# A change to a kernel

A Trainium2 kernel in raw Bass. Each change is traced through the code before it is run; then its result is given, and at the end why.

## The inputs

From the reference program:

~~~python
D_MODEL = 1024
BATCH = 1
SEQ = 512
DEPTH = 2
N_HEADS = 16
HEAD_DIM = D_MODEL // N_HEADS
D_FF = -(-8 * D_MODEL // (3 * 256)) * 256
BLOCK_Q = 128
N_A = DEPTH // 2
N_B = DEPTH - N_A
EPS = 1e-6
kernel_name = "yoco_stickbreak_fox_adaln"
_drawn_inputs = setup_inputs
def setup_inputs(seed: int = 0) -> dict:
    key = jax.random.key(seed)
    ks = jax.random.split(key, 20)
    D, H, F, dh = D_MODEL, N_HEADS, D_FF, HEAD_DIM
    f32 = jnp.float32
    def w(k, shape, fan_in, mult=1.0):
        return jax.random.normal(k, shape, f32) * (mult * fan_in ** -0.5)
    def gain(k, shape):
        return 1.0 + 0.02 * jax.random.normal(k, shape, f32)
    return {
        "x": jax.random.normal(ks[0], (BATCH, SEQ, D), f32),
        "c": jax.random.normal(ks[1], (BATCH, D), f32),
        "ada_w": w(ks[2], (DEPTH, D, 6 * D), D, 0.5),
        "ada_b": 0.02 * jax.random.normal(ks[3], (DEPTH, 6 * D), f32),
        "norm_attn_g": gain(ks[4], (DEPTH, D)),
        "norm_ffn_g": gain(ks[5], (DEPTH, D)),
        "w_ffn_in": w(ks[6], (DEPTH, D, 2 * F), D),
        "w_ffn_down": w(ks[7], (DEPTH, F, D), F),
        "sb_w_qkv": w(ks[8], (N_A, D, 3 * D), D),
        "sb_w_o": w(ks[9], (N_A, D, D), D),
        "kv_ada_w": w(ks[10], (D, 2 * D), D, 0.5),
        "kv_ada_b": 0.02 * jax.random.normal(ks[11], (2 * D,), f32),
        "kv_norm_g": gain(ks[12], (D,)),
        "w_kvf": w(ks[13], (D, 2 * D + H), D),
        "b_f": jax.random.uniform(ks[14], (H,), f32, 1.0, 4.0),
        "k_norm_g": gain(ks[15], (dh,)),
        "fox_w_q": w(ks[16], (N_B, D, D), D),
        "q_norm_g": gain(ks[17], (N_B, dh)),
        "fox_w_o": w(ks[18], (N_B, D, D), D),
    }
def setup_inputs(seed=0):
    import zlib
    import numpy as np
    out = dict(_drawn_inputs(seed))
    spreads = {}
    factors = {'norm_attn_g': 8.0,
     'norm_ffn_g': 6.88,
     'kv_ada_b': 8.0,
     'kv_norm_g': 8.0,
     'k_norm_g': 8.0,
     'q_norm_g': 8.0}
    for name, (base, spread) in spreads.items():
        noise = np.random.default_rng([zlib.crc32(name.encode()), seed]).standard_normal(out[name].shape)
        drawn = base * np.exp(spread * noise) if base else spread * noise
        out[name] = __import__('jax').numpy.asarray(drawn.astype(out[name].dtype))
    for name, factor in factors.items():
        out[name] = (out[name] * factor).astype(out[name].dtype)
    return out
~~~

## The kernel

This version passes the check below. Parts that the changes do not touch are left out, as marked.

~~~python
from contextlib import ExitStack
import concourse.bass as bass
from concourse import mybir
F32 = mybir.dt.float32
F32R = mybir.dt.float32r
ACT = mybir.ActivationFunctionType
ALU = mybir.AluOpType
AX = mybir.AxisListType
P = 128
SLOTS = 3
EPS = 1e-6
NEG = -(2.0 ** 100)
EXP_LN_SET = 6
N_CONSTS = 20
def after(eng, sem, n):
    if not isinstance(n, int) or n > 0:
        eng.wait_ge(sem, n)
def build(nc, x, c, ada_w, ada_b, norm_attn_g, norm_ffn_g, w_ffn_in, w_ffn_down, sb_w_qkv, sb_w_o,
          kv_ada_w, kv_ada_b, kv_norm_g, w_kvf, b_f, k_norm_g, fox_w_q, q_norm_g, fox_w_o, out):
    _, S, D = x.shape
    FF = w_ffn_down.shape[1]
    H = b_f.shape[0]
    DH = D // H
    KT = D // P
    FT = FF // P
    TB = S // P
    NP = H // 2
    SPAN = [S - P * i for i in range(TB)]
    OFF = [sum(SPAN[:i]) for i in range(TB)]
    PK = sum(SPAN)
    AT = [slice(o, o + n) for o, n in zip(OFF, SPAN)]
    HB = 4
    U_O, U_F, U_D, U_L = 3 * NP, 3 * NP + KT, 3 * NP + KT + 2 * FT, 3 * NP + KT + 2 * FT + 3 * KT
    CH = 512
    M_SHA, M_SCA, M_GA, M_SHF, M_SCF, M_GF = [KT * i for i in range(6)]
    M_KVSH, M_KVSC, M_L1 = 6 * KT, 7 * KT, 8 * KT
    NM = 14 * KT
    G_ATT, G_FFN, G_KV, G_C, G_K, G_Q, G_BF = 0, 2 * KT, 4 * KT, 5 * KT, 6 * KT, 6 * KT + 1, 6 * KT + 2
    NG = 6 * KT + 3
    ADA_F = 4 + NP + 2
    ADA_D = ADA_F + FT // 3
    ADA_N = NM // (CH // P)
    assert ADA_D + KT - 1 == ADA_N
    HBASE = [0, KT, 2 * KT, 4 * KT]
    with ExitStack() as ctx:
        def sem(name):
            return ctx.enter_context(nc.semaphore(name))
        def sb(scope, name, shape, dt=F32):
            return scope.enter_context(nc.sbuf_tensor(name, shape, dt))
        bank = [ctx.enter_context(nc.psum_tensor(f"bank{i}", [P, 512], F32)) for i in range(8)]
        PA, PB = bank[0], bank[1]
        OB = bank[2:4]
        Z = bank[4:8]
        MIX_BANK = [PA, PB, Z[2], Z[0], Z[1], Z[2], Z[0], Z[1]]
        xT = sb(ctx, "xT", [P, KT, S])
# ... lines 56 to 60 left out
        sq = sb(ctx, "sq", [P, 2, S])
        tmp = sb(ctx, "tmp", [P, 2, S])
        rstd = sb(ctx, "rstd", [P, S])
        ident = sb(ctx, "ident", [P, P])
        ones = sb(ctx, "ones", [P, P])
# ... lines 66 to 73 left out
        mods = sb(ctx, "mods", [P, NM])
        mod_bias = sb(ctx, "mod_bias", [P, NM])
        gains = sb(ctx, "gains", [P, NG])
        amod = sb(ctx, "amod", [P, 5, KT])
        cact = sb(ctx, "cact", [P, 2, KT])
        epsc = sb(ctx, "epsc", [P, 1])
        stat = sb(ctx, "stat", [P, 4, 4])
        fcum_dram = nc.dram_tensor("fcum_scratch", [2, H, S], F32, kind="Internal").ap()
        l0 = ExitStack()
        ada = sb(l0, "ada", [P, 4, 2, CH])
        acc = sb(l0, "acc", [P, CH])
        start_scope = ExitStack()
        x_nat = sb(start_scope, "x_nat", [P, TB, D])
        rows1 = sb(start_scope, "rows1", [P, P])
        rows2 = sb(start_scope, "rows2", [P, P])
        start_scope.close()
        a0 = ExitStack()
        att = [dict(), dict()]
        def attention_buffers(scope, l):
            b = att[l]
            b["o_hi"] = sb(scope, f"o_hi{l}", [P, NP, S], F32R)
            b["o_lo"] = sb(scope, f"o_lo{l}", [P, NP, S], F32R)
            for n in "qkv":
                b[n + "_hi"] = sb(scope, f"{n}_hi{l}", [P, 2, S], F32R)
                b[n + "_lo"] = sb(scope, f"{n}_lo{l}", [P, 2, S], F32R)
            b["p_hi"] = sb(scope, f"p_hi{l}", [P, PK], F32R)
            b["p_lo"] = sb(scope, f"p_lo{l}", [P, PK], F32R)
# ... lines 101 to 128 left out
        f1.close()
        e1 = ExitStack()
        out_nat = sb(e1, "out_nat", [P, 2, D])
        e1.close()
        raw_in = [sem(f"raw_in{i}") for i in range(SLOTS)]
        ada_in = [sem(f"ada_in{i}") for i in range(4)]
        x_in, rows_in, wf_in, fcum_out = (sem(n) for n in ("x_in", "rows_in", "wf_in", "fcum_out"))
        out_done = [sem("out_done0"), sem("out_done1")]
        frow_in = [sem("frow_in0"), sem("frow_in1")]
        split_hi, split_lo, unit_used = sem("split_hi"), sem("split_lo"), sem("unit_used")
        consts, rows_zero, wf_zero = sem("consts"), sem("rows_zero"), sem("wf_zero")
        rows_T, cols_w, silu_c = sem("rows_T"), sem("cols_w"), sem("silu_c")
        x_T, x_ready = sem("x_T"), sem("x_ready")
        acc_step, mod_sum, mod_w, amod_w = sem("acc_step"), sem("mod_sum"), sem("mod_w"), sem("amod_w")
        sq_w, sq_acc, sq_sum, rs_ln, rs_w = sem("sq_w"), sem("sq_acc"), sem("sq_sum"), sem("rs_ln"), sem("rs_w")
# ... lines 144 to 156 left out
        y_T, y_w = sem("y_T"), sem("y_w")
        def ka(w):
            return w.rearrange("(k p) n -> p k n", p=P)
        WQKV = [(ka(sb_w_qkv[0]), ka(sb_w_qkv[0]), ka(sb_w_qkv[0])), (ka(fox_w_q[0]), ka(w_kvf), ka(w_kvf))]
        CQKV = [(0, D, 2 * D), (0, 0, D)]
        WO = [ka(sb_w_o[0]), ka(fox_w_o[0])]
        DSL = bass.ds
        block = ctx.enter_context(nc.Block())
        @block.sync
        def _(sp):
            def load(u, src, nk=8):
                b, e = u
                after(sp, split_lo, b - 2 + 3 * e)
                sp.dma_start(raw[:, b % SLOTS, 0:nk, :], src).then_inc(raw_in[b % SLOTS], 16)
            sp.wait_ge(rows_zero, 1)
            rows = [(rows1, 0, ada_b[0]), (rows1, 6 * KT, kv_ada_b), (rows1, 8 * KT, ada_b[1]),
                    (rows2, G_ATT, norm_attn_g[0]), (rows2, G_ATT + KT, norm_attn_g[1]),
                    (rows2, G_FFN, norm_ffn_g[0]), (rows2, G_FFN + KT, norm_ffn_g[1]),
                    (rows2, G_KV, kv_norm_g), (rows2, G_C, c[0])]
            for t, r, v in rows:
                n = v.shape[0] // P
                sp.dma_start(t[r:r + n, :], v.rearrange("(r q) -> r q", q=P)).then_inc(rows_in, 16)
            for i, g in ((0, k_norm_g), (1, q_norm_g[0])):
                for j in range(2):
                    sp.dma_start(rows2[G_K + i:G_K + i + 1, j * DH:(j + 1) * DH],
                                 g.rearrange("(r q) -> r q", r=1)).then_inc(rows_in, 16)
            sp.dma_start(rows2[G_BF:G_BF + 1, 0:H], b_f.rearrange("(r q) -> r q", r=1)).then_inc(rows_in, 16)
            sp.dma_start(x_nat[:, :, :], x[0].rearrange("(b p) d -> p b d", p=P)).then_inc(x_in, 16)
            for l in range(2):
                base = U_L * l
                def load_qkv(p, static):
                    for i, j in enumerate((1, 2, 0) if static and l else (0, 1, 2)):
                        u = (base + i, p)
                        load(u, WQKV[l][j][:, :, DSL(p * P + CQKV[l][j], P)] if not static else
                             WQKV[l][j][:, :, p * P + CQKV[l][j]:p * P + CQKV[l][j] + P])
                load_qkv(0, True)
                with sp.Fori(1, NP) as p:
                    load_qkv(p, False)
                for j in range(KT):
                    load((base + U_O + j, 0), WO[l][:, :, j * P:(j + 1) * P])
                w_in, w_dn = ka(w_ffn_in[l]), ka(w_ffn_down[l])
                load((base + U_F, 0), w_in[:, :, 0:P])
# ... lines 199 to 206 left out
            for b in range(TB):
                sp.wait_ge(y_w, 2 * (b + 1))
                sp.dma_start(out[0, b * P:(b + 1) * P, :], out_nat[:, b % 2, :]).then_inc(out_done[b % 2], 16)
            for s in range(2):
                sp.wait_ge(out_done[s], 16 * TB // 2)
        @block.gpsimd
        def _(pool):
            pool.memset(rows2[:, :], 0.0).then_inc(rows_zero, 1)
            pool.memset(ident[:, :], 0.0).then_inc(consts, 1)
            pool.memset(ones[:, :], 1.0).then_inc(consts, 1)
            pool.memset(headones[:, :], 0.0).then_inc(consts, 1)
            pool.memset(epsc[:, :], EPS).then_inc(consts, 1)
            pool.wait_ge(consts, 4)
            pool.affine_select(out=ident[:, :], in_=ident[:, :], compare_op=ALU.not_equal, fill=1.0,
                               base=0, pattern=[[-1, P]], channel_multiplier=1).then_inc(consts, 1)
            pool.wait_ge(consts, 5)
            pool.memset(headones[0:DH, 0:DH], 1.0).then_inc(consts, 1)
            pool.wait_ge(consts, 6)
            pool.memset(headones[DH:P, DH:P], 1.0).then_inc(consts, 1)
            pool.wait_ge(consts, 7)
            pool.tensor_copy(ident_r[:, :], ident[:, :]).then_inc(consts, 1)
            pool.tensor_copy(ones_r[:, :], ones[:, :]).then_inc(consts, 1)
            n = 9
            for dst, val, cmp, step in ((negones_r, -1.0, None, 0), (negtri_r, -1.0, ALU.is_ge, -1),
                                        (maskS_r, NEG, ALU.is_ge, -1), (maskF_r, NEG, ALU.is_gt, 1)):
                pool.memset(build_tmp[:, :], val).then_inc(consts, 1)
                n += 1
                pool.wait_ge(consts, n)
                if cmp is not None:
                    pool.affine_select(out=build_tmp[:, :], in_=build_tmp[:, :], compare_op=cmp, fill=0.0,
                                       base=0, pattern=[[step, P]], channel_multiplier=-step).then_inc(consts, 1)
                    n += 1
                    pool.wait_ge(consts, n)
                pool.tensor_copy(dst[:, :], build_tmp[:, :]).then_inc(consts, 1)
                n += 1
                pool.wait_ge(consts, n)
            assert n == N_CONSTS
            def load_ada(ch, w, col):
                wv = w.rearrange("(r k p) n -> r p k n", k=2, p=P)
                for r in range(4):
                    after(pool, acc_step, 8 * ch - 6 + 2 * r)
                    pool.dma_start(ada[:, r, :, :], wv[r][:, :, col]).then_inc(ada_in[r], 16)
            for ch in range(4):
                load_ada(ch, ada_w[0], slice(CH * ch, CH * ch + CH))
            with pool.Fori(4, 12) as ch:
                load_ada(ch, ada_w[0], DSL(ch * CH, CH))
            with pool.Fori(0, 4) as ch:
                load_ada(ch + 12, kv_ada_w, DSL(ch * CH, CH))
            with pool.Fori(0, 12) as ch:
                load_ada(ch + 16, ada_w[1], DSL(ch * CH, CH))
            pool.wait_ge(acc_step, 8 * ADA_N)
            pool.dma_start(wf_raw[:, :, :], ka(w_kvf)[:, :, 2 * D:2 * D + H]).then_inc(wf_in, 16)
            pool.memset(wf_hi[:, :, :].bitcast(F32), 0.0).then_inc(wf_zero, 1)
            pool.memset(wf_lo[:, :, :].bitcast(F32), 0.0).then_inc(wf_zero, 1)
# ... lines 261 to 264 left out
            def load_frow(s, p, static):
                for hb in range(2):
                    src = fcum_dram[:, 2 * p + hb, :] if static else \
                        fcum_dram[:, DSL(2 * p + hb, 1), :].rearrange("a b s -> a (b s)")
                    pool.dma_start(frow[32 * hb:32 * hb + 2, s, :].bitcast(F32), src).then_inc(frow_in[s], 16)
            load_frow(0, 0, True)
            load_frow(1, 1, True)
# ... lines 272 to 276 left out
        def _(pe):
            def mm(dst, w, m, start, stop):
                return nc.tensor.matmul(dst, w, m, start=start, stop=stop, skip_group_check=True)
            def passes(dst, wh, wl, xh, xl, start, stop):
                mm(dst, wh, xh, start, False)
                mm(dst, wh, xl, False, False)
                return mm(dst, wl, xh, False, stop)
            def unit(dst, u, xh, xl, nk=8, k0=0, start=True, stop=True, ready=None):
                b, e = u
                s = b % SLOTS
                after(pe, split_lo, b + 1 + 3 * e)
                for k in range(nk):
                    if ready:
                        ready(k0 + k)
                    last = passes(dst, w_hi[:, s, k, :], w_lo[:, s, k, :], xh[:, k0 + k, :], xl[:, k0 + k, :],
                                  start and k == 0, stop and k == nk - 1)
                last.then_inc(unit_used, 1)
            def together(units, ready):
                for _, u in units:
                    pe.wait_ge(split_lo, u + 1)
                for k in range(KT):
                    ready(k)
                    for dst, u in units:
                        last = passes(dst, w_hi[:, u % SLOTS, k, :], w_lo[:, u % SLOTS, k, :], h_hi[:, k, :],
                                      h_lo[:, k, :], k == 0, k == KT - 1)
                        if k == KT - 1:
                            last.then_inc(unit_used, 1)
            def modulation(ch, b):
                after(pe, acc_step, 8 * ch + 8)
                after(pe, mod_w, ch)
                for j in range(4):
                    last = mm(b[:, j:j + 1], acc[:, j * P:(j + 1) * P], ones[:, 0:1], j == 0, True)
                last.then_inc(mod_sum, 1)
            def sum_squares(n):
                pe.wait_ge(sq_acc, (KT - 2) * n)
                mm(PA[:, :], ones[:, :], tmp[:, 0, :], True, False)
                pe.wait_ge(sq_w, KT * (n + 1))
                mm(PA[:, :], ones[:, :], sq[:, 1, :], False, True).then_inc(sq_sum, 1)
            def scores(l, p, s, h, hb, first=False):
                b = att[l]
                r = slice(DH * hb, DH * hb + DH)
                G = 8 * p + 4 * hb
# ... lines 319 to 325 left out
                for i in range(HB):
                    if l == 0:
                        after(pe, phi_w, G + i - 3)
                        n = SPAN[i]
                        passes(Z[i][:, 0:n], b["k_hi"][r, s, i * P:(i + 1) * P], b["k_lo"][r, s, i * P:(i + 1) * P],
                               b["q_hi"][r, s, i * P:S], b["q_lo"][r, s, i * P:S], True, False)
                        mm(Z[i][:, 0:P], ident_r[:, :], maskS_r[:, :], False, True).then_inc(z_sum, 1)
                    else:
                        after(pe, plo_w, 8 * NP + G + i - 3)
# ... lines 335 to 337 left out
                        mm(Z[i][:, 0:n], ones_r[32 * hb:32 * hb + 2, :], frow[32 * hb:32 * hb + 2, s, 0:n], False, False)
                        mm(Z[i][:, n - P:n], ident_r[:, :], maskF_r[:, :], False, True).then_inc(z_sum, 1)
            def middle(l, p, hb):
                G = 8 * p + 4 * hb
# ... lines 342 to 359 left out
            def weigh(l, p, s, hb):
                b = att[l]
                G = 8 * p + 4 * hb
# ... lines 363 to 373 left out
            def project_q(l, p):
                after(pe, vT_w, NP * l + p)
                if l == 0:
                    after(pe, mod_w, p + 3)
                unit(PA[:, :], (U_L * l, p), h_hi, h_lo)
            def sum_q(l, p):
                if l == 1:
                    after(pe, qk_sq, 2 * p + 1)
                    after(pe, vlo_w, NP * l + p)
                    mm(PB[:, :], headones[:, :], sq[:, 0, :], True, True).then_inc(qk_sum, 1)
            def project_k(l, p):
                if l == 0:
                    after(pe, vlo_w, p)
                    unit(PB[:, :], (U_L * l + 1, p), h_hi, h_lo)
                else:
                    after(pe, qk_ln, 2 * p + 1)
                    unit(PB[:, :], (U_L * l + 1, p), hk_hi, hk_lo)
            def sum_k(l, p):
                if l == 1:
                    after(pe, qk_sq, 2 * p + 2)
                    after(pe, qk_n, 2 * p + 1)
                    mm(PA[:, :], headones[:, :], sq[:, 0, :], True, True).then_inc(qk_sum, 1)
            def project_v(l, p):
                if l == 0:
                    after(pe, qlo_w, p + 1)
                    unit(PA[:, :], (U_L * l + 2, p), h_hi, h_lo)
                else:
                    after(pe, qk_ln, 2 * p + 2)
                    unit(PA[:, :], (U_L * l + 2, p), hk_hi, hk_lo)
            def transpose_v(l, p, b=PB):
                after(pe, vT_w, NP * l + p + 1)
                if b is PB:
                    after(pe, qk_n if l else klo_w, 2 * p + 2 if l else p + 1)
                for i in range(TB):
                    last = nc.tensor.transpose(b[:, i * P:(i + 1) * P], sq[:, 1, i * P:(i + 1) * P], ident[:, :])
                last.then_inc(v_T, 1)
            def mix(l, t, k0, k1):
# ... lines 411 to 427 left out
                if k1 == KT:
                    last.then_inc(unit_used, 1)
            def step(l, p, s, h, first=False, last=False):
                scores(l, p, s, h, 0, first)
                if not first:
# ... lines 433 to 448 left out
                    project_v(l, p + 1)
                middle(l, p, 1)
                if not last:
                    transpose_v(l, p + 1)
                    if l == 0:
                        modulation(p + 4, PA)
            pe.wait_ge(consts, N_CONSTS)
            pe.wait_ge(rows_in, 16 * 14)
            nc.tensor.transpose(Z[0][:, 0:NM], rows1[0:NM, :], ident[0:NM, 0:NM]).then_inc(rows_T, 1)
            nc.tensor.transpose(Z[1][:, 0:NG], rows2[0:NG, :], ident[0:NG, 0:NG]).then_inc(rows_T, 1)
            pe.wait_ge(x_in, 16)
            for t in range(KT):
                after(pe, x_ready, t - 1)
                for b in range(TB):
                    last = nc.tensor.transpose(OB[t % 2][:, b * P:(b + 1) * P], x_nat[:, b, t * P:(t + 1) * P],
                                               ident[:, :])
                last.then_inc(x_T, 1)
            for t in range(KT):
                pe.wait_ge(sq_w, t + 1)
                mm(PA[:, :], ones[:, :], sq[:, t % 2, :], t == 0, t == KT - 1).then_inc(sq_sum, 1)
            for ch in range(4):
                modulation(ch, PB)
            for l in range(2):
                base = U_L * l
                hb0, hb1 = HBASE[2 * l], HBASE[2 * l + 1]
                if l == 0:
                    pe.wait_ge(mod_w, 4)
                    together([(PA[:, :], 0), (PB[:, :], 1)], lambda k: pe.wait_ge(hlo_w, k + 1))
                    project_v(0, 0)
                    transpose_v(0, 0)
                else:
                    pe.wait_ge(wfs_lo, 1)
                    pe.wait_ge(split_lo, base + 1)
                    pe.wait_ge(mod_w, ADA_N)
                    dst = ((OB[0], wf_hi, wf_lo), (PB, w_hi[:, base % SLOTS], w_lo[:, base % SLOTS]))
                    for k in range(KT):
# ... lines 485 to 491 left out
                    pe.wait_ge(qk_sq, 1)
                    mm(Z[0][:, :], headones[:, :], sq[:, 0, :], True, True).then_inc(qk_sum, 1)
                    transpose_v(1, 0, Z[3])
                    unit(PA[:, :], (base + 2, 0), h_hi, h_lo, ready=lambda k: pe.wait_ge(hlo_w, hb0 + KT + k + 1))
                    pe.wait_ge(qk_sq, 2)
                    mm(Z[1][:, :], headones[:, :], sq[:, 0, :], True, True).then_inc(qk_sum, 1)
                step(l, 0, 0, 0, first=True)
                with pe.Fori(0, NP // 2 - 1) as i:
# ... lines 500 to 515 left out
                def feed(u, e, r, free, ch=None):
                    after(pe, m_w, free)
                    unit(bank[2 + 2 * r][:, :], (u, e), h_hi, h_lo)
                    if ch is not None:
                        modulation(ch, PB)
                    unit(bank[3 + 2 * r][:, :], (u + 1, e), h_hi, h_lo)
                def feed3(i):
                    for r in range(3):
                        feed(base + U_F + 2 + 2 * r, 2 * i, r, FT * l + 3 * i + max(r - 1, 0),
                             ch=i + ADA_F if l == 0 and r == 2 else None)
# ... lines 526 to 531 left out
                def down(t, s, first=False):
                    if not first:
                        pe.wait_ge(x_ready, KT * (2 * l + 2) + t - 1)
                    for j, (k0, k1) in enumerate(((0, 8), (8, 16), (16, FT))):
                        if l == 0 and j == 1 and not first:
                            modulation(t + ADA_D - 1, PB)
                        unit(bank[2 + s][:, :], (base + U_D + j, t), m_hi, m_lo, k1 - k0, k0, j == 0, j == 2,
                             ready=(lambda k: pe.wait_ge(mlo_w, FT * l + k + 1)) if first else None)
# ... lines 540 to 555 left out
        def _(act):
            A = nc.scalar.activation
            def exp_ln_tables():
                act.add_instruction(mybir.InstLoadActFuncSet(name=nc.get_next_instruction_name(),
                                                             act_func_set_id=EXP_LN_SET, ins=[], outs=[]))
            def split(u):
                b, e = u
                s = b % SLOTS
                after(act, unit_used, b - 2 + 3 * e)
                after(act, raw_in[s], 16 * (b // SLOTS + 1 + e))
                nc.scalar.copy(w_hi[:, s, :, :], raw[:, s, :, :]).then_inc(split_hi, 1)
            def square(n, t, s):
                after(act, x_ready, KT * n + t + 1)
                if n == 0:
                    after(act, sq_sum, t - 1)
                elif not isinstance(t, int) or t > 2:
                    act.wait_ge(sq_acc, (KT - 2) * (n - 1) + t - 2)
                src = xT[:, t, :] if isinstance(t, int) else xT[:, DSL(t, 1), :].rearrange("q a s -> q (a s)")
                dst = tmp[:, 0, :] if n > 0 and isinstance(t, int) and t == 0 else sq[:, s, :]
                A(dst, src, ACT.Square).then_inc(sq_w, 1)
            def norm(n, between=None):
                act.wait_ge(sq_sum, KT + n)
                A(rstd[:, :], PA[:, :], ACT.Ln, bias=epsc[:, 0:1], scale=1.0 / D).then_inc(rs_ln, 1)
                act.wait_ge(rs_ln, n + 1)
                A(rstd[:, :], rstd[:, :], ACT.Exp, scale=-0.5).then_inc(rs_w, 1)
                sets = {0: [(M_SHA, h_hi)], 1: [(M_SHF, h_hi)], 2: [(M_KVSH, hk_hi), (M_L1 + M_SHA, h_hi)],
                        3: [(M_L1 + M_SHF, h_hi)]}[n]
                for m, (sh, hi) in enumerate(sets):
                    for t in range(KT):
                        act.wait_ge(ht_w, HBASE[n] + KT * m + t + 1)
                        A(hi[:, t, :], tmp[:, t % 2, :], ACT.Identity,
                          bias=mods[:, sh + t:sh + t + 1]).then_inc(hhi_w, 1)
                        if m == 1:
                            between(t)
            def chain(l, p, hb):
                G = 8 * p + 4 * hb
# ... lines 592 to 609 left out
            def soft_highs(l, p, hb):
                G = 8 * p + 4 * hb
                for i in range(HB if l == 0 else 0):
                    after(act, soft_w, G + i + 1)
                    after(act, r_sum, G + i - 3)
                    nc.scalar.copy(soft_hi[:, AT[i]], soft[:, AT[i]]).then_inc(softhi_w, 1)
            def weights(l, p, hb):
                G = 8 * p + 4 * hb
                for i in range(HB):
                    after(act, r_sum, 8 * NP * l + G + i + 1)
                    after(act, pv, 8 * NP * l + G + i - 3)
                    if l == 0:
                        A(wgt[:, AT[i]], Z[i][:, 0:SPAN[i]], ACT.Exp)
                        A(att[0]["p_hi"][:, AT[i]], Z[i][:, 0:SPAN[i]], ACT.Exp).then_inc(phi_w, 1)
                    else:
                        nc.scalar.copy(att[1]["p_hi"][:, AT[i]], Z[i][:, 0:SPAN[i]]).then_inc(phi_w, 1)
            def out_hi(l, p, hb):
                r = slice(DH * hb, DH * hb + DH)
                after(act, pv, 8 * NP * l + 8 * p + 4 * hb + HB)
                dst = att[l]["o_hi"]
                dst = dst[r, p, :] if isinstance(p, int) else dst[r, DSL(p, 1), :].rearrange("q a s -> q (a s)")
                nc.scalar.copy(dst, OB[hb][r, :]).then_inc(ohi_w, 1)
            def q_first(l, p, s):
                after(act, unit_used, U_L * l + 3 * p + 1)
                if l == 0:
                    A(att[0]["q_hi"][:, s, :], PA[:, :], ACT.Copy, scale=DH ** -0.5).then_inc(qhi_w, 1)
                else:
                    A(sq[:, 0, :], PA[:, :], ACT.Square).then_inc(qk_sq, 1)
            def k_first(l, p, s):
                after(act, unit_used, U_L * l + 3 * p + 2)
                if l == 0:
                    nc.scalar.copy(att[0]["k_hi"][:, s, :], PB[:, :]).then_inc(khi_w, 1)
                else:
                    A(sq[:, 0, :], PB[:, :], ACT.Square).then_inc(qk_sq, 1)
            def head_ln(l, p, j):
                if l == 0:
                    return
                after(act, qk_sum, 2 * p + j + 1)
                A(rstd[:, :], (PA if j else PB)[:, :], ACT.Ln, bias=epsc[:, 0:1], scale=1.0 / DH).then_inc(qk_ln, 1)
            def head_norm(l, p, s, j):
                if l == 0:
                    return
                n = 2 * p + j + 1
                after(act, qk_ln, n)
                A(rstd[:, :], rstd[:, :], ACT.Exp, scale=-0.5).then_inc(qk_rs, 1)
                after(act, qk_n, n)
                nc.scalar.copy(att[1]["k_hi" if j else "q_hi"][:, s, :], tmp[:, j, :]).then_inc(khi_w if j else qhi_w, 1)
            def v_rows(l, p):
                after(act, unit_used, U_L * l + 3 * p + 3)
                nc.scalar.copy(sq[:, 1, :], PA[:, :]).then_inc(vT_w, 1)
            def v_last(l, p, s):
                after(act, v_T, NP * l + p + 1)
                nc.scalar.copy(att[l]["v_hi"][:, s, :], PB[:, :]).then_inc(vhi_w, 1)
# ... lines 663 to 690 left out
                    v_rows(l, p + 1)
                weights(l, p, 1)
                if not last:
                    v_last(l, p + 1, 1 - s)
                    split((base + 2, p + 2))
            exp_ln_tables()
            act.wait_ge(cols_w, 2)
            A(cact[:, 0, :], gains[:, G_C:G_C + KT], ACT.Exp, scale=-1.0).then_inc(silu_c, 1)
            for j in range(3):
                split((j, 0))
            for t in range(KT):
                square(0, t, t % 2)
            for l in range(2):
                base = U_L * l
                if l == 1:
                    act.wait_ge(wf_in, 16)
                    act.wait_ge(wf_zero, 2)
                    nc.scalar.copy(wf_hi[:, :, 0:H], wf_raw[:, :, :]).then_inc(wfs_hi, 1)
                    exp_ln_tables()
                if l == 0:
# ... lines 711 to 718 left out
                else:
                    def between(t):
# ... lines 721 to 723 left out
                        if t == 2:
                            act.wait_ge(unit_used, base + 1)
                            A(sq[:, 0, :], PB[:, :], ACT.Square).then_inc(qk_sq, 1)
                            act.wait_ge(f_act, 1)
                            A(f_soft, f_soft, ACT.Exp, scale=-1.0).then_inc(f_act, 1)
# ... lines 729 to 771 left out
                def feed(u, e, n, r):
                    b = (tmp[:, 0, :], tmp[:, 1, :], sq[:, 0, :])[r]
                    after(act, unit_used, u + 1 + 3 * e)
                    after(act, mlo_w, n - 2)
                    A(b, bank[2 + 2 * r][:, :], ACT.Silu).then_inc(silu_w, 1)
                    split((u + 3, e))
                    after(act, m_w, n + 1)
                    f = n - FT * l
                    dst = mid[l][0]
                    dst = dst[:, f, :] if isinstance(f, int) else dst[:, DSL(f, 1), :].rearrange("q a s -> q (a s)")
                    nc.scalar.copy(dst, b).then_inc(mhi_w, 1)
                    split((u + 4, e))
                def feed3(i):
                    for r in range(3):
                        feed(base + U_F + 2 + 2 * r, 2 * i, FT * l + 3 * i + 1 + r, r)
# ... lines 787 to 790 left out
                def down(t, s, more=3):
                    for j in range(more):
                        split((base + U_D + 3 + j, t))
                    if l == 0:
                        square(2, t, s)
# ... lines 796 to 801 left out
        def _(dve):
            V = nc.vector
            def split(u):
                b, e = u
                s = b % SLOTS
                after(dve, split_hi, b + 1 + 3 * e)
                V.tensor_tensor(w_lo[:, s, :, :], raw[:, s, :, :], w_hi[:, s, :, :].bitcast(F32),
                                ALU.subtract).then_inc(split_lo, 1)
            def lo(dst, v, hi):
                return V.tensor_tensor(dst, v, hi.bitcast(F32), ALU.subtract)
            def ada_chunk(ch, parts=range(4)):
                for o in range(2 * parts[0], 2 * parts[-1] + 2):
                    r, k = o // 2, o % 2
                    if k == 0:
                        after(dve, ada_in[r], 16 * ch + 16)
                    cc = cact[:, 1, o:o + 1]
                    if o == 0:
                        after(dve, mod_sum, ch)
                        V.tensor_scalar(acc[:, :], ada[:, r, k, :], cc, None, ALU.mult).then_inc(acc_step, 1)
                    else:
                        after(dve, acc_step, 8 * ch + o)
                        V.scalar_tensor_tensor(acc[:, :], ada[:, r, k, :], cc, acc[:, :], ALU.mult,
                                               ALU.add).then_inc(acc_step, 1)
            def mods_out(ch, b):
                after(dve, mod_sum, ch + 1)
                o = slice(4 * ch, 4 * ch + 4) if isinstance(ch, int) else DSL(4 * ch, 4)
                V.tensor_tensor(mods[:, o], b[:, 0:4], mod_bias[:, o], ALU.add).then_inc(mod_w, 1)
            def gain(j, sc, g):
                V.scalar_tensor_tensor(amod[:, j, :], mods[:, sc:sc + KT], 1.0, gains[:, g:g + KT], ALU.add,
                                       ALU.mult).then_inc(amod_w, 1)
            def norm(n, between=None):
                sets = {0: [(0, M_SHA, h_hi, h_lo)], 1: [(1, M_SHF, h_hi, h_lo)],
                        2: [(3, M_KVSH, hk_hi, hk_lo), (2, M_L1 + M_SHA, h_hi, h_lo)],
                        3: [(4, M_L1 + M_SHF, h_hi, h_lo)]}[n]
                dve.wait_ge(rs_w, n + 1)
                def modulated(m, t):
                    if KT * m + t >= 2:
                        dve.wait_ge(hlo_w, HBASE[n] + KT * m + t - 1)
                    V.scalar_tensor_tensor(tmp[:, t % 2, :], xT[:, t, :], amod[:, sets[m][0], t:t + 1], rstd[:, :],
                                           ALU.mult, ALU.mult).then_inc(ht_w, 1)
                def low(m, t):
                    _, sh, hi, lo_ = sets[m]
                    dve.wait_ge(hhi_w, HBASE[n] + KT * m + t + 1)
                    V.scalar_tensor_tensor(lo_[:, t, :], tmp[:, t % 2, :], mods[:, sh + t:sh + t + 1],
                                           hi[:, t, :].bitcast(F32), ALU.add, ALU.subtract).then_inc(hlo_w, 1)
                order = [(m, t) for m in range(len(sets)) for t in range(KT)]
                modulated(*order[0])
                for a, b in zip(order, order[1:] + [None]):
                    if b:
                        modulated(*b)
                    low(*a)
                    if a[0] == 1:
                        between(a[1])
            def add_squares(n, t, s):
                after(dve, sq_w, KT * n + t + 1)
                if not isinstance(t, int) or t > 1:
                    dve.wait_ge(sq_acc, (KT - 2) * (n - 1) + t - 1)
                V.tensor_tensor(tmp[:, 0, :], tmp[:, 0, :], sq[:, s, :], ALU.add).then_inc(sq_acc, 1)
            def add_x(stage, t, src, unit_n, g):
                after(dve, unit_used, unit_n)
                if isinstance(t, int):
                    d, gc = xT[:, t, :], mods[:, g + t:g + t + 1]
                else:
                    d, gc = xT[:, DSL(t, 1), :].rearrange("q a s -> q (a s)"), mods[:, DSL(t + g, 1)]
                V.scalar_tensor_tensor(d, src, gc, d, ALU.mult, ALU.add).then_inc(x_ready, 1)
            def chain(l, p, hb):
                G = 8 * p + 4 * hb
# ... lines 869 to 889 left out
            def weights(l, p, hb):
                G = 8 * p + 4 * hb
                b = att[l]
                for i in range(HB):
                    after(dve, phi_w, 8 * NP * l + G + i + 1)
                    src = Z[i][:, 0:SPAN[i]] if l else wgt[:, AT[i]]
                    lo(b["p_lo"][:, AT[i]], src, b["p_hi"][:, AT[i]]).then_inc(plo_w, 1)
            def out_lo(l, p, hb):
                r = slice(DH * hb, DH * hb + DH)
                after(dve, ohi_w, 2 * NP * l + 2 * p + hb + 1)
                hi, lo_ = att[l]["o_hi"], att[l]["o_lo"]
                if isinstance(p, int):
                    hi, lo_ = hi[r, p, :], lo_[r, p, :]
                else:
                    hi, lo_ = (t[r, DSL(p, 1), :].rearrange("q a s -> q (a s)") for t in (hi, lo_))
                lo(lo_, OB[hb][r, :], hi).then_inc(olo_w, 1)
            def q_last(l, p, s):
                b = att[l]
                if l == 0:
                    after(dve, qhi_w, p + 1)
                    V.scalar_tensor_tensor(b["q_lo"][:, s, :], PA[:, :], DH ** -0.5, b["q_hi"][:, s, :].bitcast(F32),
                                           ALU.mult, ALU.subtract).then_inc(qlo_w, 1)
                else:
                    after(dve, qk_rs, 2 * p + 1)
                    V.scalar_tensor_tensor(tmp[:, 0, :], PA[:, :], gains[:, G_Q:G_Q + 1], rstd[:, :], ALU.mult,
                                           ALU.mult).then_inc(qk_n, 1)
                    after(dve, qhi_w, NP + p + 1)
                    lo(b["q_lo"][:, s, :], tmp[:, 0, :], b["q_hi"][:, s, :]).then_inc(qlo_w, 1)
            def k_last(l, p, s):
                b = att[l]
                if l == 0:
                    after(dve, khi_w, p + 1)
                    lo(b["k_lo"][:, s, :], PB[:, :], b["k_hi"][:, s, :]).then_inc(klo_w, 1)
                else:
                    after(dve, qk_rs, 2 * p + 2)
                    V.scalar_tensor_tensor(tmp[:, 1, :], PB[:, :], gains[:, G_K:G_K + 1], rstd[:, :], ALU.mult,
                                           ALU.mult).then_inc(qk_n, 1)
                    after(dve, khi_w, NP + p + 1)
                    lo(b["k_lo"][:, s, :], tmp[:, 1, :], b["k_hi"][:, s, :]).then_inc(klo_w, 1)
            def v_last(l, p, s):
                after(dve, vhi_w, NP * l + p + 1)
                lo(att[l]["v_lo"][:, s, :], PB[:, :], att[l]["v_hi"][:, s, :]).then_inc(vlo_w, 1)
            def step(l, p, s, first=False, last=False):
                base = U_L * l
                def ada_part(r):
                    if l == 0:
                        ada_chunk(p + 4, [r])
# ... lines 937 to 965 left out
            dve.wait_ge(rows_T, 2)
            V.tensor_copy(mod_bias[:, :], Z[0][:, 0:NM]).then_inc(cols_w, 1)
            V.tensor_copy(gains[:, :], Z[1][:, 0:NG]).then_inc(cols_w, 1)
            dve.wait_ge(silu_c, 1)
            dve.wait_ge(cols_w, 2)
            V.tensor_scalar(cact[:, 0, :], cact[:, 0, :], 1.0, None, ALU.add).then_inc(silu_c, 1)
            dve.wait_ge(silu_c, 2)
            V.reciprocal(cact[:, 0, :], cact[:, 0, :]).then_inc(silu_c, 1)
            dve.wait_ge(silu_c, 3)
            V.tensor_tensor(cact[:, 1, :], cact[:, 0, :], gains[:, G_C:G_C + KT], ALU.mult).then_inc(silu_c, 1)
            V.tensor_scalar(gains[:, G_Q:G_Q + 1], gains[:, G_Q:G_Q + 1], DH ** -0.5, None, ALU.mult).then_inc(silu_c, 1)
            for t in range(KT):
                dve.wait_ge(x_T, t + 1)
                V.tensor_copy(xT[:, t, :], OB[t % 2][:, :]).then_inc(x_ready, 1)
            dve.wait_ge(silu_c, 5)
            for ch in range(4):
                ada_chunk(ch)
                mods_out(ch, PB)
            for j in range(3):
                split((j, 0))
            dve.wait_ge(mod_w, 4)
            gain(0, M_SCA, G_ATT)
            dve.wait_ge(amod_w, 1)
            for l in range(2):
                base = U_L * l
                if l == 0:
                    norm(0)
                    q_last(0, 0, 0)
                    k_last(0, 0, 0)
                    split((0, 1))
                    split((1, 1))
                    split((2, 1))
                    v_last(0, 0, 0)
                else:
                    def between(t):
                        if t == 0:
                            dve.wait_ge(f_sum, 1)
                            V.tensor_scalar(f_relu, OB[0][0:H, :], gains[0:H, G_BF:G_BF + 1], None,
                                            ALU.add).then_inc(f_y, 1)
                        if t == 1:
                            dve.wait_ge(f_act, 1)
                            V.tensor_scalar(f_relu, f_relu, -1.0, 0.0, ALU.mult, ALU.max).then_inc(f_dve, 1)
                        if t == 3:
                            dve.wait_ge(f_act, 3)
                            dve.wait_ge(f_dve, 1)
                            V.tensor_tensor_scan(f_relu, f_relu, f_soft, 0.0, ALU.add, ALU.add).then_inc(f_dve, 1)
                        if t == 5:
                            dve.wait_ge(f_act, 4)
                            lo(f_lo, f_relu, f_hi).then_inc(f_split, 1)
                        if t == 7:
                            dve.wait_ge(qk_rs, 1)
                            dve.wait_ge(hlo_w, HBASE[3])
                            V.scalar_tensor_tensor(tmp[:, 1, :], PB[:, :], gains[:, G_K:G_K + 1], k_rstd, ALU.mult,
                                                   ALU.mult).then_inc(qk_n, 1)
                    norm(2, between)
                    dve.wait_ge(khi_w, NP + 1)
                    lo(att[1]["k_lo"][:, 0, :], tmp[:, 1, :], att[1]["k_hi"][:, 0, :]).then_inc(klo_w, 1)
                    dve.wait_ge(vhi_w, NP + 1)
                    lo(att[1]["v_lo"][:, 0, :], Z[3][:, :], att[1]["v_hi"][:, 0, :]).then_inc(vlo_w, 1)
# ... lines 1025 to 1071 left out
                def feed3(i):
                    for r in range(3):
                        feed(base + U_F + 2 + 2 * r, 2 * i, FT * l + 3 * i + 1 + r, r,
                             i + ADA_F if l == 0 else None)
# ... lines 1076 to 1079 left out
                def down(t, s, more=3, take=True, make=True, add=True):
                    for j in range(min(more, 2)):
                        split((base + U_D + 3 + j, t))
                    if l == 0 and take:
                        mods_out(t + ADA_D - 1, PB)
                    if l == 0 and make:
                        ada_chunk(t + ADA_D)
                    add_x(2 * l + 2, t, bank[2 + s][:, :], base + U_D + 3 + 3 * t, ml + M_GF)
                    if more == 3:
                        split((base + U_D + 5, t))
                    if l == 0 and add:
                        add_squares(2, t, s)
# ... lines 1092 to 1110 left out
_NAMES = ["x", "c", "ada_w", "ada_b", "norm_attn_g", "norm_ffn_g", "w_ffn_in", "w_ffn_down", "sb_w_qkv", "sb_w_o",
          "kv_ada_w", "kv_ada_b", "kv_norm_g", "w_kvf", "b_f", "k_norm_g", "fox_w_q", "q_norm_g", "fox_w_o"]
def kernel(**inputs):
    import numpy as np
    import concourse.bacc as bacc
    from concourse.bass_utils import run_bass_kernel_spmd
    nc = bacc.Bacc("TRN2", target_bir_lowering=False, num_devices=1)
    arrays = {n: np.ascontiguousarray(inputs[n]) for n in _NAMES}
    aps = [nc.dram_tensor(n, arrays[n].shape, F32, kind="ExternalInput").ap() for n in _NAMES]
    res = nc.dram_tensor("result", arrays["x"].shape, F32, kind="ExternalOutput").ap()
    build(nc, *aps, res)
    return run_bass_kernel_spmd(nc, [arrays], core_ids=[0]).results[0]["result"]
~~~

## The check

Each version is built for the chip and then run in the instruction-level simulator with its race detector on. The run must end, and the outputs must be finite and agree with the reference within bounds. A version can fail by a data race, a semaphore race, a deadlock, NaN or inf, wrong values, a read of memory that it has not written, or a refusal by the build. The simulator fills memory that was never written with NaN and refuses most reads of bytes that still belong to an earlier tile.

## Change 1, to the kernel above

~~~diff
--- before.py
+++ after.py
@@ -82,10 +82,12 @@
         l0 = ExitStack()
         ada = sb(l0, "ada", [P, 4, 2, CH])
         acc = sb(l0, "acc", [P, CH])
+        ACC = [acc[:, :], tmp[:, 0, :], tmp[:, 1, :], acc[:, :]]
         start_scope = ExitStack()
         x_nat = sb(start_scope, "x_nat", [P, TB, D])
         rows1 = sb(start_scope, "rows1", [P, P])
         rows2 = sb(start_scope, "rows2", [P, P])
+        ada_first = sb(start_scope, "ada_first", [P, 4, KT, CH])
         start_scope.close()
         a0 = ExitStack()
         att = [dict(), dict()]
@@ -132,6 +134,7 @@
         e1.close()
         raw_in = [sem(f"raw_in{i}") for i in range(SLOTS)]
         ada_in = [sem(f"ada_in{i}") for i in range(4)]
+        first_in = [[sem(f"first_in{i}{j}") for j in range(2)] for i in range(4)]
         x_in, rows_in, wf_in, fcum_out = (sem(n) for n in ("x_in", "rows_in", "wf_in", "fcum_out"))
         out_done = [sem("out_done0"), sem("out_done1")]
         frow_in = [sem("frow_in0"), sem("frow_in1")]
@@ -168,20 +171,15 @@
                 b, e = u
                 after(sp, split_lo, b - 2 + 3 * e)
                 sp.dma_start(raw[:, b % SLOTS, 0:nk, :], src).then_inc(raw_in[b % SLOTS], 16)
-            sp.wait_ge(rows_zero, 1)
-            rows = [(rows1, 0, ada_b[0]), (rows1, 6 * KT, kv_ada_b), (rows1, 8 * KT, ada_b[1]),
-                    (rows2, G_ATT, norm_attn_g[0]), (rows2, G_ATT + KT, norm_attn_g[1]),
-                    (rows2, G_FFN, norm_ffn_g[0]), (rows2, G_FFN + KT, norm_ffn_g[1]),
-                    (rows2, G_KV, kv_norm_g), (rows2, G_C, c[0])]
-            for t, r, v in rows:
-                n = v.shape[0] // P
-                sp.dma_start(t[r:r + n, :], v.rearrange("(r q) -> r q", q=P)).then_inc(rows_in, 16)
-            for i, g in ((0, k_norm_g), (1, q_norm_g[0])):
-                for j in range(2):
-                    sp.dma_start(rows2[G_K + i:G_K + i + 1, j * DH:(j + 1) * DH],
-                                 g.rearrange("(r q) -> r q", r=1)).then_inc(rows_in, 16)
-            sp.dma_start(rows2[G_BF:G_BF + 1, 0:H], b_f.rearrange("(r q) -> r q", r=1)).then_inc(rows_in, 16)
-            sp.dma_start(x_nat[:, :, :], x[0].rearrange("(b p) d -> p b d", p=P)).then_inc(x_in, 16)
+            for ch in range(4):
+                for h in range(2):
+                    k = slice(h * KT // 2, (h + 1) * KT // 2)
+                    sp.dma_start(ada_first[:, ch, k, :],
+                                 ka(ada_w[0])[:, k, CH * ch:CH * (ch + 1)]).then_inc(first_in[ch][h], 16)
+                if ch == 0:
+                    sp.dma_start(x_nat[:, :, :], x[0].rearrange("(b p) d -> p b d", p=P)).then_inc(x_in, 16)
+                else:
+                    load((ch - 1, 0), ka(sb_w_qkv[0])[:, :, (ch - 1) * D:(ch - 1) * D + P])
             for l in range(2):
                 base = U_L * l
                 def load_qkv(p, static):
@@ -189,7 +187,8 @@
                         u = (base + i, p)
                         load(u, WQKV[l][j][:, :, DSL(p * P + CQKV[l][j], P)] if not static else
                              WQKV[l][j][:, :, p * P + CQKV[l][j]:p * P + CQKV[l][j] + P])
-                load_qkv(0, True)
+                if l == 1:
+                    load_qkv(0, True)
                 with sp.Fori(1, NP) as p:
                     load_qkv(p, False)
                 for j in range(KT):
@@ -241,14 +240,17 @@
                 n += 1
                 pool.wait_ge(consts, n)
             assert n == N_CONSTS
+            def pieces(w):
+                wv = w.rearrange("(r k p) n -> r p k n", k=2, p=P)
+                return [wv[r] for r in range(4)]
             def load_ada(ch, w, col):
-                wv = w.rearrange("(r k p) n -> r p k n", k=2, p=P)
-                for r in range(4):
-                    after(pool, acc_step, 8 * ch - 6 + 2 * r)
-                    pool.dma_start(ada[:, r, :, :], wv[r][:, :, col]).then_inc(ada_in[r], 16)
-            for ch in range(4):
-                load_ada(ch, ada_w[0], slice(CH * ch, CH * ch + CH))
-            with pool.Fori(4, 12) as ch:
+                for r, piece in enumerate(pieces(w)):
+                    pool.wait_ge(acc_step, 8 * ch - 6 + 2 * r)
+                    pool.dma_start(ada[:, r, :, :], piece[:, :, col]).then_inc(ada_in[r], 16)
+            pool.wait_ge(acc_step, 24)
+            for r, piece in enumerate(pieces(ada_w[0])):
+                pool.dma_start(ada[:, r, :, :], piece[:, :, 4 * CH:5 * CH]).then_inc(ada_in[r], 16)
+            with pool.Fori(5, 12) as ch:
                 load_ada(ch, ada_w[0], DSL(ch * CH, CH))
             with pool.Fori(0, 4) as ch:
                 load_ada(ch + 12, kv_ada_w, DSL(ch * CH, CH))
@@ -303,9 +305,13 @@
                             last.then_inc(unit_used, 1)
             def modulation(ch, b):
                 after(pe, acc_step, 8 * ch + 8)
-                after(pe, mod_w, ch)
+                first = isinstance(ch, int) and ch < 4
+                if not first:
+                    after(pe, mod_w, ch)
                 for j in range(4):
-                    last = mm(b[:, j:j + 1], acc[:, j * P:(j + 1) * P], ones[:, 0:1], j == 0, True)
+                    o = 4 * ch + j if first else j
+                    last = mm(b[:, o:o + 1], (ACC[ch] if first else acc)[:, j * P:(j + 1) * P], ones[:, 0:1],
+                              o == 0, True)
                 last.then_inc(mod_sum, 1)
             def sum_squares(n):
                 pe.wait_ge(sq_acc, (KT - 2) * n)
@@ -452,20 +458,22 @@
                     transpose_v(l, p + 1)
                     if l == 0:
                         modulation(p + 4, PA)
-            pe.wait_ge(consts, N_CONSTS)
-            pe.wait_ge(rows_in, 16 * 14)
+            pe.wait_ge(consts, 5)
+            pe.wait_ge(rows_in, 16 * 12)
             nc.tensor.transpose(Z[0][:, 0:NM], rows1[0:NM, :], ident[0:NM, 0:NM]).then_inc(rows_T, 1)
             nc.tensor.transpose(Z[1][:, 0:NG], rows2[0:NG, :], ident[0:NG, 0:NG]).then_inc(rows_T, 1)
             pe.wait_ge(x_in, 16)
-            for t in range(KT):
-                after(pe, x_ready, t - 1)
-                for b in range(TB):
-                    last = nc.tensor.transpose(OB[t % 2][:, b * P:(b + 1) * P], x_nat[:, b, t * P:(t + 1) * P],
-                                               ident[:, :])
-                last.then_inc(x_T, 1)
-            for t in range(KT):
-                pe.wait_ge(sq_w, t + 1)
-                mm(PA[:, :], ones[:, :], sq[:, t % 2, :], t == 0, t == KT - 1).then_inc(sq_sum, 1)
+            for t in range(KT + 2):
+                if t < KT:
+                    after(pe, x_ready, t - 1)
+                    for b in range(TB):
+                        last = nc.tensor.transpose(OB[t % 2][:, b * P:(b + 1) * P],
+                                                   x_nat[:, b, t * P:(t + 1) * P], ident[:, :])
+                    last.then_inc(x_T, 1)
+                if t >= 2:
+                    pe.wait_ge(sq_w, t - 1)
+                    mm(PA[:, :], ones[:, :], sq[:, t % 2, :], t == 2, t == KT + 1).then_inc(sq_sum, 1)
+            pe.wait_ge(consts, N_CONSTS)
             for ch in range(4):
                 modulation(ch, PB)
             for l in range(2):
@@ -694,12 +702,29 @@
                     v_last(l, p + 1, 1 - s)
                     split((base + 2, p + 2))
             exp_ln_tables()
+            act.wait_ge(rows_zero, 1)
+            rows = [(rows1, 0, ada_b[0]), (rows1, 6 * KT, kv_ada_b), (rows1, 8 * KT, ada_b[1]),
+                    (rows2, G_KV, kv_norm_g), (rows2, G_C, c[0])]
+            for t, r, v in rows:
+                n = v.shape[0] // P
+                act.dma_start(t[r:r + n, :], v.rearrange("(r q) -> r q", q=P)).then_inc(rows_in, 16)
+            for r, g in ((G_ATT, norm_attn_g), (G_FFN, norm_ffn_g)):
+                act.dma_start(rows2[r:r + 2 * KT, :], g.rearrange("l (r q) -> (l r) q", q=P)).then_inc(rows_in, 16)
+            for i, g in ((0, k_norm_g), (1, q_norm_g[0])):
+                for j in range(2):
+                    act.dma_start(rows2[G_K + i:G_K + i + 1, j * DH:(j + 1) * DH],
+                                  g.rearrange("(r q) -> r q", r=1)).then_inc(rows_in, 16)
+            act.dma_start(rows2[G_BF:G_BF + 1, 0:H], b_f.rearrange("(r q) -> r q", r=1)).then_inc(rows_in, 16)
             act.wait_ge(cols_w, 2)
             A(cact[:, 0, :], gains[:, G_C:G_C + KT], ACT.Exp, scale=-1.0).then_inc(silu_c, 1)
+            for t in range(KT + 1):
+                if t < KT:
+                    act.wait_ge(x_T, t + 1)
+                    nc.scalar.copy(xT[:, t, :], OB[t % 2][:, :]).then_inc(x_ready, 1)
+                if t > 0:
+                    square(0, t - 1, (t - 1) % 2)
             for j in range(3):
                 split((j, 0))
-            for t in range(KT):
-                square(0, t, t % 2)
             for l in range(2):
                 base = U_L * l
                 if l == 1:
@@ -813,7 +838,7 @@
                 for o in range(2 * parts[0], 2 * parts[-1] + 2):
                     r, k = o // 2, o % 2
                     if k == 0:
-                        after(dve, ada_in[r], 16 * ch + 16)
+                        after(dve, ada_in[r], 16 * (ch - 3))
                     cc = cact[:, 1, o:o + 1]
                     if o == 0:
                         after(dve, mod_sum, ch)
@@ -974,15 +999,24 @@
             dve.wait_ge(silu_c, 3)
             V.tensor_tensor(cact[:, 1, :], cact[:, 0, :], gains[:, G_C:G_C + KT], ALU.mult).then_inc(silu_c, 1)
             V.tensor_scalar(gains[:, G_Q:G_Q + 1], gains[:, G_Q:G_Q + 1], DH ** -0.5, None, ALU.mult).then_inc(silu_c, 1)
-            for t in range(KT):
-                dve.wait_ge(x_T, t + 1)
-                V.tensor_copy(xT[:, t, :], OB[t % 2][:, :]).then_inc(x_ready, 1)
             dve.wait_ge(silu_c, 5)
             for ch in range(4):
-                ada_chunk(ch)
-                mods_out(ch, PB)
-            for j in range(3):
-                split((j, 0))
+                for o in range(KT):
+                    cc, src = cact[:, 1, o:o + 1], ada_first[:, ch, o, :]
+                    if o % (KT // 2) == 0:
+                        dve.wait_ge(first_in[ch][o // (KT // 2)], 16)
+                    if o == 0:
+                        if ch == 3:
+                            dve.wait_ge(mod_sum, 1)
+                        V.tensor_scalar(ACC[ch], src, cc, None, ALU.mult).then_inc(acc_step, 1)
+                    else:
+                        dve.wait_ge(acc_step, 8 * ch + o)
+                        V.scalar_tensor_tensor(ACC[ch], src, cc, ACC[ch], ALU.mult, ALU.add).then_inc(acc_step, 1)
+                if ch == 2:
+                    split((0, 0))
+            split((1, 0))
+            dve.wait_ge(mod_sum, 4)
+            V.tensor_tensor(mods[:, 0:16], PB[:, 0:16], mod_bias[:, 0:16], ALU.add).then_inc(mod_w, 4)
             dve.wait_ge(mod_w, 4)
             gain(0, M_SCA, G_ATT)
             dve.wait_ge(amod_w, 1)
@@ -990,6 +1024,7 @@
                 base = U_L * l
                 if l == 0:
                     norm(0)
+                    split((2, 0))
                     q_last(0, 0, 0)
                     k_last(0, 0, 0)
                     split((0, 1))
~~~

### Trace

1. The hunks, in order.
- `ACC` names `acc`, `tmp[:, 0, :]`, `tmp[:, 1, :]`, `acc`. `ada_first` [P, 4, 8, 512] joins `start_scope`.
- Eight semaphores `first_in[ch][h]`.
- SP: row loads removed. Eight `ada_first` loads, `x_nat` and the first three weight loads are issued up front, and the static `load_qkv` stays for l = 1 only.
- Pool: chunks 0..3 leave `ada`, chunk 4 is static, and the loop starts at 5.
- PE: chunks 0..3 go to PB columns 0..15. Constant and row waits change, and transposes interleave with the square sums.
- ACT: row DMAs, copies OB to `xT`, squares, then splits.
- DVE: `ada_in` count, first four chunks, one 16-column `mods` write with `mod_w` +4, and `split((2, 0))` after `norm(0)`.

2. Does the space hold? `start_scope` is x_nat 16384 + rows 512 + 512 + ada_first 65536 = 82944 bytes. In layer 0's FFN, `feed3` still runs modulation chunks, so `ada` and `acc` are live beside `mid[0]`, whose high and low parts each span FT = 22 blocks of 512 fp32: 2 × 45056 = 90112 bytes. The permanent buffers are live there too. The allocation lines of `mid` are left out, but a passing kernel held 90112 bytes above those buffers, more than 82944. Nothing points to an overflow.

3. Does `ada_first` now lie under attention buffers written too early? It covers the range of `o_lo`, q/k/v and beyond. The first visible writer is ACT's `q_first`, after `unit_used` 1. That unit waited for `hlo_w`, produced by DVE in `norm(0)`, which follows `dve.wait_ge(mod_w, 4)`. `mod_w` 4 follows `mod_sum` 4, and PE's chunk 3 waited for `acc_step` 32, so every read of `ada_first` is complete. `x_nat` and the rows were read by PE before those units, and `x_T`/`rows_T` completions were consumed. The other overlay buffers' allocations are left out; the printed writers are all ordered.

4. Are the bytes of `ada_first` there before they are read? SP writes k blocks 0..3 and 4..7 of each chunk, one semaphore per DMA. DVE waits `first_in[ch][o // (KT // 2)]` for 16 at o = 0 and o = 4. The Trainium skill says the full 16 means all data landed, and no semaphore is shared. Closed.

5. Row counts. ACT issues 5 + 2 + 4 + 1 = 12 DMAs and PE waits 16 * 12. `"l (r q) -> (l r) q"` gives 16 rows at G_ATT = 0 and at G_FFN = 16. G_KV = 32, G_C = 40, then G_K, G_Q, G_BF at 48..50, so NG = 51. rows1 gets 48 + 16 + 48 = 112 = NM rows. `act.wait_ge(rows_zero, 1)` orders the memset of `rows2` first.

6. Is `consts` 5 enough for the early PE work? Counts 1..4 are ident, ones, headones and epsc memsets. Pool waits for 4, then `affine_select` gives 5, so 5 implies a finished `ident` and `ones`. ACT's read of `epsc` follows `sq_sum`, which follows that PE wait. The r-typed constants keep `consts` N_CONSTS before the first modulation.

7. Can the interleaved transposes deadlock or overwrite?
- PE t = 0, 1: transposes to OB[0], OB[1], `x_T` 2.
- ACT t = 0: copy, `x_ready` 1. t = 1: copy, then square 0, `sq_w` 1.
- PE t = 2: needs `x_ready` 1, writes OB[0], `x_T` 3, then needs `sq_w` 1, reads sq[0], `sq_sum` 1.
- Middle, ACT t = 5: needs `x_T` 6, copies, and square 4 needs `sq_sum` 3, so sq[0]'s tile 2 was read. PE reached `sq_sum` 3 at t = 4, before `x_T` 6 at t = 5.
- Last: PE t = 9 needs `sq_w` 8, reads sq[1], ends at `sq_sum` 8, which `norm(0)` waits for.

The OB bank written at t was drained by copy t - 2. `square` waits `x_ready` t + 1 for its own engine's `xT` write. The start flag falls on t = 2 and nothing else writes PA until `together`.

8. DVE no longer writes `xT`: is its read in `norm(0)` ordered? `dve.wait_ge(rs_w, 1)` follows ACT's `sq_sum` 8 and thus all eight `x_ready` waits. Closed.

9. Accumulators. Chunk 0 uses `acc`, 1 and 2 use `tmp`, 3 reuses `acc` after `dve.wait_ge(mod_sum, 1)`, when PE has read chunk 0. Each later op waits `8 * ch + o`: chunk 1's second waits 9, chunk 3's last 31. In startup nothing else writes `tmp`, because `square` with n = 0 selects `sq`. `modulated(0, 0)` rewrites `tmp` only after `mod_sum` 4. Chunk 4's `after(dve, mod_sum, ch)` asks for 4 before rewriting `acc`.

10. Does dropping `mod_w` between the first four chunks corrupt PB? Column o = 4 * ch + j gets one matmul each. Only o = 0 has start, clearing the bank's bits; the Trainium skill says a matmul without `first_mm` overwrites where the bit is clear, and the columns are disjoint. DVE reads columns 0..15 after `mod_sum` 4, and PE next writes PB after `pe.wait_ge(mod_w, 4)`. Bank access is therefore ordered both ways.

11. `then_inc(mod_w, 4)`: the Trainium skill lists compute increments as 1, while its DMA increments are 16. Could the build refuse 4? The call carries an amount in every use; no printed code shows a compute increment above 1. The count is right: waits are ≥ 4, and the total still reaches 28. This is residual risk, not a shown fault.

12. Pool counts. Chunk 4 writes fresh `ada` slots, and DVE waits `16 * (4 - 3)` = 16. Chunk 5 waits `acc_step` 34 + 2r, the count after chunk 4's ops 2r and 2r + 1. Chunk 27 waits 210 + 2r, and DVE waits 16 * 24 = 384; loads are 1 + 7 + 4 + 12 = 24. Closed.

13. Weights. Units 0, 1, 2 read columns 0, D, 2D, as `CQKV[0]` gives. DVE's `split((0, 0))` in chunk 2 waits `split_hi` 1, issued by ACT after the square loop, which needs nothing from DVE past `silu_c` and the rows. `together` needs `split_lo` 1 and 2, both before `norm(0)`. `project_v(0, 0)` needs 3; `split((2, 0))` needs only ACT's earlier split. SP's unit (2, 1) waits `split_lo` 3 before reusing raw slot 2. ACT's layer-0 startup lines are partly left out, but no printed wait inside `norm(0)` needs the third split.

14. Startup cycle: ACT issues rows, PE transposes, DVE gives `cols_w` 2, ACT gives `silu_c` 1, DVE proceeds. ACT waits for nothing later from DVE before the splits. No cycle.

15. Nothing found fails. The riskiest new access is reading `tmp` as an accumulator on PE before `norm(0)` rewrites it, closed by `dve.wait_ge(mod_sum, 4)`. The remaining risks are the increment of 4 and unseen overlay allocations. The forecast is a pass.

Verdict before the run: it passes the check (chance of passing: 86 in 100).

### Result

The version passed the check.

## Why change 1 passed

A near version deadlocked:

~~~text
DeadlockException: Deadlock detected!
simulate(): machine quiescent with 24 timeline(s) still parked — deadlock:
  core 0 I-4631: parked on SemWait { wait: SyncWait { sync_type: semaphore, id: 138, ant_name: Some("sq_sum"), wait_mode: sem_ge_imm, wait_value: Some(1), wait_reg: None }, receive_overhead_ns: 8 }
  core 0 I-6480: parked on SemWait { wait: SyncWait { sync_type: semaphore, id: 121, ant_name: Some("split_hi"), wait_mode: sem_ge_imm, wait_value: Some(1), wait_reg: None }, receive_overhead_ns: 7 }
[cut]
~~~

From that version to this one (the hunks that bear on the fault; 6 others are left out):

~~~diff
--- before.py
+++ after.py
@@ -460,14 +464,15 @@
             nc.tensor.transpose(Z[1][:, 0:NG], rows2[0:NG, :], ident[0:NG, 0:NG]).then_inc(rows_T, 1)
             pe.wait_ge(x_in, 16)
-            for t in range(KT):
-                after(pe, x_ready, t - 1)
-                for b in range(TB):
-                    last = nc.tensor.transpose(OB[t % 2][:, b * P:(b + 1) * P], x_nat[:, b, t * P:(t + 1) * P],
-                                               ident[:, :])
-                last.then_inc(x_T, 1)
+            for t in range(KT + 2):
+                if t < KT:
+                    after(pe, x_ready, t - 1)
+                    for b in range(TB):
+                        last = nc.tensor.transpose(OB[t % 2][:, b * P:(b + 1) * P],
+                                                   x_nat[:, b, t * P:(t + 1) * P], ident[:, :])
+                    last.then_inc(x_T, 1)
+                if t >= 2:
+                    pe.wait_ge(sq_w, t - 1)
+                    mm(PA[:, :], ones[:, :], sq[:, t % 2, :], t == 2, t == KT + 1).then_inc(sq_sum, 1)
             pe.wait_ge(consts, N_CONSTS)
-            for t in range(KT):
-                pe.wait_ge(sq_w, t + 1)
-                mm(PA[:, :], ones[:, :], sq[:, t % 2, :], t == 0, t == KT - 1).then_inc(sq_sum, 1)
             for ch in range(4):
                 modulation(ch, PB)
~~~

The easiest place to break is the loop among PE, ACT and OB/`sq`. ACT now does both the copy out of OB (`x_ready`) and the squares, and `square(0, t, ...)` has `after(act, sq_sum, t - 1)` to protect the two `sq` slots. PE must therefore sum squares while it is still transposing. The line that does so is `if t >= 2:` inside `for t in range(KT + 2)`: at t = 2 PE waits `sq_w` 1 and gives `sq_sum` 1. ACT's third square then proceeds, and its later copies free OB.

The near version ran all eight transposes before the first sum. ACT copied tiles 0 to 3 (`x_ready` 4), then met square 2, which needs `sq_sum` 1. PE could finish t = 5 but needed `x_ready` 5 at t = 6, so it never reached the sums. The message shows I-4631 parked on `sq_sum` 1, likely that square, and I-6480 on `split_hi` 1, likely DVE's `split((0, 0))` behind ACT's unissued split. PE's own wait is cut, so its `x_ready` is read from the code.

Before change 1 DVE made the copies, so ACT's squares could not hold up the transposes. The deciding rule comes from the code: in-order queues with counting waits.

On a chip. No chip run of this version is shown, and a pass in the simulator leaves that open.

The trace in hindsight. The forecast was right. Step 7 decided it: it walks PE t = 0, 1, 2 and ACT t = 5, with `sq_sum` 3 given at PE t = 4, which is the interleaving the near version lacked. The final step named the `tmp` accumulators as riskiest; they are sound, but the near run points to step 7's loop. Step 2 estimated `mid` from left-out allocations, step 3 rested partly on unseen overlays, and step 13 admitted partly unseen ACT lines. The result settles that `then_inc(mod_w, 4)` builds and runs in the simulator, and that the buffers fit.

To carry over. When one engine takes over both draining a bank for another and a step that waits on that other engine's later result, walk the two queues trip by trip and check that the result is issued inside the loop, before the drain it blocks.
